# A change to a kernel

A Trainium2 kernel in Tile for eight cores. Each change is traced through the code before it is run; then its result is given, and at the end why.

## The inputs

From the reference program:

~~~python
D_MODEL = 1024
BATCH = 1
SEQ = 1024
DEPTH = 2
HEAD_DIM = 64
DIFF_HEADS = D_MODEL // (4 * HEAD_DIM)
FOX_HEADS = D_MODEL // (2 * HEAD_DIM)
DIFF_QK = DIFF_HEADS * 2 * HEAD_DIM
DIFF_V = DIFF_HEADS * 2 * HEAD_DIM
FOX_QK = FOX_HEADS * HEAD_DIM
FOX_V = FOX_HEADS * HEAD_DIM
ATTN_IN_SPLIT = (DIFF_QK, DIFF_QK, DIFF_V, FOX_QK, FOX_QK, FOX_V, FOX_HEADS)
ATTN_IN_WIDTH = sum(ATTN_IN_SPLIT)
ATTN_OUT_WIDTH = DIFF_V + FOX_V
Q_BLOCK = 128
FORGET_BIAS_INIT = 3.0
RNN_BLOCK_W = 128
RNN_WIDTH = (4 * D_MODEL // 3) // RNN_BLOCK_W * RNN_BLOCK_W
RNN_BLOCKS = RNN_WIDTH // RNN_BLOCK_W
CONV_WIDTH = 4
RG_C = 8.0
D_FF = 4 * D_MODEL
PLE_DIM = 256
N_ATTN_LAYERS = (DEPTH + 1) // 2
N_REC_LAYERS = DEPTH // 2
NORM_EPS = 1e-6
SUBLN_EPS = 1e-5
kernel_name = "hybrid_diff_fox_rglru_block"
~~~

## The kernel

This version passes the check below.

~~~python
import math
import numpy as np
import ml_dtypes
from concourse import mybir
import concourse.bass as bass
from concourse.libnrt import PhysicalAddress, get_dma_mask_from_physical, logical_to_physical_core_id
from concourse.kernels.custom_comms.operand import DstId, remote_transfer
BF = mybir.dt.bfloat16
F32 = mybir.dt.float32
ACT = mybir.ActivationFunctionType
ALU = mybir.AluOpType
AX = mybir.AxisListType
ET = mybir.EngineType
G8 = [list(range(8))]
NEG = -1.0e30
LAM0 = 0.8 - 0.6 * math.exp(0.0)
RING = 16
NENG = 8
def input_shard_spec():
    tok = ("core_a", "core_b", "hbm")
    return {"x": (None, tok, None), "p": (None, None, tok, None)}
def _phys(logical, node_id_4):
    return logical_to_physical_core_id(logical, node_id_4, trn_type="TRN2")
def _to_rank0(arm):
    rank = arm.logical % 8
    dst = _phys(arm.logical - rank, arm.node_id_4)
    free = get_dma_mask_from_physical(int(arm) % 128, dst)
    engines = [e for e in range(16) if free >> e & 1][:NENG]
    assert len(engines) == NENG, (arm, free)
    return rank, PhysicalAddress.from_phys(dst), sum(1 << e for e in engines)
def _tables():
    bf = ml_dtypes.bfloat16
    qi = np.arange(128)
    eye = np.eye(128, dtype=np.float32)
    maskN = np.where(qi[None, :] > qi[:, None], NEG, 0.0)
    cb = np.concatenate([eye, maskN, np.ones((128, 128))], axis=1).astype(bf)
    tri = (qi[:, None] <= qi[None, :]).astype(np.float32)
    cf = np.concatenate([tri, np.ones((128, 128)), eye], axis=1).astype(np.float32)
    pc = np.zeros((8, 128, 20), np.float32)
    aug = np.zeros((8, 12, 1024), np.float32)
    tpos = np.arange(1024)
    for r in range(8):
        pc[r, :, 0:8] = (np.arange(8) < r)[None, :]
        if r > 0:
            pc[r, :, 8 + r - 1] = 1.0
        pc[r, :, 16] = 1.0 if r == 0 else 0.0
        pc[r, :, 17] = 0.0 if r == 0 else 1.0
        sl = 2.0 ** (-8.0 * (r // 2 + 1) / 4)
        aug[r, 0:3] = 1.0
        aug[r, 3] = -sl * 128 * (tpos // 128)
        aug[r, 4] = -sl * (tpos % 128)
        aug[r, 6] = sl * 128 * (tpos // 128)
        aug[r, 7] = sl * (tpos % 128)
        aug[r, 9:12] = 1.0
    sel = np.zeros((10, 10, 128), np.float32)
    for n in range(10):
        sel[n, n] = 1.0
    return cb, cf, pc, aug.astype(bf), sel.reshape(10, 1280).astype(bf)
def kernel(tc, ins, outs):
    nc = tc.nc
    PS = bass.MemoryType.PSUM
    cb_np, cf_np, pc_np, aug_np, sel_np = _tables()
    t_cb = nc.inline_tensor(cb_np, name="cb_tab")
    t_cf = nc.inline_tensor(cf_np, name="cf_tab")
    t_pc = nc.inline_tensor(pc_np, name="pc_tab")
    t_aug = nc.inline_tensor(aug_np, name="aug_tab")
    t_sel = nc.inline_tensor(sel_np, name="sel_tab")
    pid = nc.sync.partition_id()
    with (
        tc.tile_pool(name="cst", bufs=1) as cst,
        tc.tile_pool(name="wst", bufs=RING) as wst,
        tc.tile_pool(name="psa", bufs=4, space=PS) as psa,
        tc.manual_schedule(engines={ET.PE, ET.Activation, ET.DVE, ET.Pool, ET.SP}),
    ):
        _body(tc, nc, ins, outs, cst, wst, psa, pid, t_cb, t_cf, t_pc, t_aug, t_sel)
def _body(tc, nc, ins, outs, cst, wst, psa, pid, t_cb, t_cf, t_pc, t_aug, t_sel):
    V_, S_, P_, T_ = nc.vector, nc.scalar, nc.gpsimd, nc.tensor
    dma = nc.sync.dma_start
    cnt = [0]
    def nm(s):
        cnt[0] += 1
        return f"{s}_{cnt[0]}"
    def pa(shape=(128, 512), dt=F32):
        return psa.tile(list(shape), dt, name=nm("pa"), tag="pa")
    def pb(dt=F32):
        return psb.tile([128, 1024], dt, name=nm("pb"), tag="pb")
    YS = [slice(0, 512), slice(512, 768), slice(768, 1024)]
    def ytiles():
        return [psf.tile([128, 512], F32, name=nm("y"), tag="y")[:, 0:sl.stop - sl.start] for sl in YS]
    def wtile(dt=BF):
        return wst.tile([128, 4096 if dt == BF else 2048], dt, name=nm("w"), tag="w")
    def load_rows(src, r0, nk, then=None):
        t = wtile()
        v = t[:, 0:nk * 1024].rearrange("p (k n) -> p k n", n=1024)
        s = src[r0:r0 + nk * 128, :].rearrange("(k p) n -> p k n", p=128)
        for k in range(nk):
            if k == 2 and then is not None:
                then()
            dma(out=v[:, k], in_=s[:, k])
        return v
    def load_cols(src, c0, n, then=None, at=4, t=None, ks=(0, 2, 4, 6)):
        t = wtile() if t is None else t
        v = t[:, 0:8 * n].rearrange("p (k n) -> p k n", n=n)
        s = src[:, c0:c0 + n].rearrange("(k p) n -> p k n", p=128)
        for k in ks:
            if k == at and then is not None:
                then()
            dma(out=v[:, k:k + 2], in_=s[:, k:k + 2])
        return v
    def exchange(i, out, in_, **pat):
        inc = cc.remote_dma_broadcast_einops(out, in_, remote_sem=cc.sems[i], **pat)
        cc.wait_inc(cc.sems[i], inc, acquire=[out])
    gscr = cst.tile([128, 8], BF, name="gscr")
    gscr32 = cst.tile([128, 1], F32, name="gscr32")
    def gate_loads(i, src):
        dma(out=gscr[:, i:i + 1] if src.dtype == BF else gscr32[:], in_=src)
    def filler(n, rhs):
        ps = pa()
        for _ in range(n):
            T_.matmul(ps[:], ident, rhs, start=True, stop=True)
    sA = tc.tile_pool(name="sA", bufs=1)
    sa = sA.__enter__()
    evD = sa.tile([128, 8, 128], BF, name="evD")
    evF = sa.tile([128, 8, 64], BF, name="evF")
    evH = cst.tile([128, 8, 30], BF, name="evH")
    evC = cst.tile([128, 8, 20], F32, name="evC")
    xgt = [wtile(), wtile()]
    xg = [xgt[j // 2][:, (j % 2) * 2048:(j % 2 + 1) * 2048].rearrange("p (r f) -> p r f", r=8) for j in range(4)]
    ccm = tc.collective(replica_groups=G8, shared_outs=xg + [evD[:], evF[:], evH[:], evC[:]], sems=8)
    cc = ccm.__enter__()
    wqk = sa.tile([128, 8, 256], BF, name="wqk")
    wv = sa.tile([128, 8, 193], BF, name="wv")
    def wcols(c0):
        return ins["attn_w_in"][0, :, c0].rearrange("(k p) n -> p k n", p=128)
    xo = cst.tile([128, 1024], BF, name="xo")
    cb = cst.tile([128, 384], BF, name="cb")
    ident, mN, onesb = cb[:, 0:128], cb[:, 128:256], cb[:, 256:384]
    prow0 = sa.tile([8, 128], BF, name="prow0")
    dma(out=xo[:], in_=ins["x"][0, :, :])
    dma(out=cb[:], in_=t_cb[:, :])
    dma(out=prow0[:], in_=ins["ln_mix_pre"][0, :].rearrange("(k p) -> k p", p=128))
    dma(out=wqk[:, :, 0:64], in_=wcols(bass.ds(pid * 64, 64)))
    dma(out=wqk[:, :, 64:128], in_=wcols(bass.ds(pid * 64 + 1536, 64)))
    dma(out=wqk[:, :, 128:192], in_=wcols(bass.ds(pid * 64 + 512, 64)))
    dma(out=wqk[:, :, 192:256], in_=wcols(bass.ds(pid * 64 + 2048, 64)))
    qTd = sa.tile([70, 1024], BF, name="qTd")
    kTd = sa.tile([70, 1024], BF, name="kTd")
    qTf = sa.tile([70, 1024], BF, name="qTf")
    kTf = sa.tile([70, 1024], BF, name="kTf")
    dma(out=qTd[64:70, :], in_=t_aug[bass.ds(pid, 1), 0:6, :].rearrange("o r t -> (o r) t"))
    dma(out=kTd[64:70, :], in_=t_aug[bass.ds(pid, 1), 6:12, :].rearrange("o r t -> (o r) t"))
    gbc = cst.tile([128, 6, 1024], BF, name="gbc")
    for i, (n, l) in enumerate([("ple_norm", 0), ("ple_norm", 1), ("ln_mix_post", 0), ("ln_mlp_post", 0), ("ln_mix_post", 1), ("ln_mlp_post", 1)]):
        dma(out=gbc[0:1, i, :], in_=ins[n][l:l + 1, :])
    mineX = [sa.tile([128, 256], BF, name=f"mineX{j}") for j in range(4)]
    S_.preload_act_table_set("natural_log_exp_and_others")
    eps6 = cst.tile([128, 1], F32, name="eps6")
    V_.memset(eps6[:], 1e-6)
    tiny = cst.tile([128, 1], F32, name="tiny")
    V_.memset(tiny[:], 1e-30)
    mhalf = cst.tile([128, 8], F32, name="mhalf")
    V_.memset(mhalf[:], -0.5)
    zeros8 = cst.tile([128, 8], F32, name="zeros8")
    V_.memset(zeros8[:], 0.0)
    kc = sa.tile([128, 8, 70], BF, name="kc")
    qc = sa.tile([128, 8, 70], BF, name="qc")
    P_.memset(kc[:], 0.0)
    P_.memset(qc[:], 0.0)
    P_.memset(kc[:, :, 67:70], 1.0)
    P_.memset(qc[:, :, 64:67], 1.0)
    junk = sa.tile([128, 1024], BF, name="junk", tag="jk")
    ss = sa.tile([128, 2], F32, name="ss")
    rs = sa.tile([128, 1], F32, name="rs")
    V = sa.tile([128, 8, 193], BF, name="V")
    z18 = sa.tile([128, 18], F32, name="z18")
    g0 = sa.tile([128, 8], F32, name="g0")
    S_.activation(junk[:, 0:512], xo[:, 0:512], ACT.Square, scale=1.0 / 32, accum_out=ss[:, 0:1])
    V_.scalar_tensor_tensor(junk[:, 512:1024], xo[:, 512:1024], 1.0 / 1024, xo[:, 512:1024], op0=ALU.mult, op1=ALU.mult, accum_out=ss[:, 1:2])
    V_.scalar_tensor_tensor(rs[:], ss[:, 0:1], 1e-6, ss[:, 1:2], op0=ALU.add, op1=ALU.add)
    P_.tensor_tensor(rs[:], rs[:], mhalf[:, 0:1], ALU.pow)
    pp0 = pa((128, 8), BF)
    T_.transpose(pp0[:], prow0[:], cb[0:8, 0:8])
    V_.tensor_copy(g0[:], pp0[:])
    filler(4, xo[:, 0:512])
    rsh = sa.tile([128, 1], BF, name="rsh")
    rsl = sa.tile([128, 1], F32, name="rsl")
    dgh = sa.tile([128, 128], BF, name="dgh")
    dgl = sa.tile([128, 128], BF, name="dgl")
    V_.tensor_copy(rsh[:], rs[:])
    V_.tensor_scalar(dgh[:], ident, rs[:], None, op0=ALU.mult)
    V_.tensor_tensor(rsl[:], rs[:], rsh[:], ALU.subtract)
    V_.tensor_scalar(dgl[:], ident, rsl[:], None, op0=ALU.mult)
    for j in range(4):
        hp = pa((128, 256))
        for i in range(2):
            k = 2 * j + i
            T_.matmul(hp[:, i * 128:(i + 1) * 128], xo[:, k * 128:(k + 1) * 128], dgh[:], start=(i == 0), stop=False)
            T_.matmul(hp[:, i * 128:(i + 1) * 128], xo[:, k * 128:(k + 1) * 128], dgl[:], start=False, stop=(i == 1))
        for i in range(2):
            k = 2 * j + i
            if j % 2 == 0:
                V_.tensor_scalar(mineX[j][:, i * 128:(i + 1) * 128], hp[:, i * 128:(i + 1) * 128], g0[:, k:k + 1], None, op0=ALU.mult)
            else:
                S_.mul(mineX[j][:, i * 128:(i + 1) * 128], hp[:, i * 128:(i + 1) * 128], g0[:, k:k + 1])
        exchange(j, xg[j], mineX[j][:], repeat="R p f -> S p R f")
    filler(4, xo[:, 0:512])
    for i in range(6):
        P_.partition_broadcast(gbc[:, i, :], gbc[0:1, i, :])
    P_.tensor_scalar(ss[:], ss[:], 1.0, 0.0, op0=ALU.mult, op1=ALU.add)
    gate_loads(0, mineX[3][:, 0:1])
    dma(out=wv[:, :, 64:65], in_=wcols(bass.ds(pid + 3072, 1)))
    dma(out=wv[:, :, 0:64], in_=wcols(bass.ds(pid * 64 + 2560, 64)))
    dma(out=wv[:, :, 65:193], in_=wcols(bass.ds((pid // 2) * 128 + 1024, 128)))
    def small0():
        dma(out=prow[0:8, :], in_=ins["ln_mix_pre"][1, :].rearrange("(k p) -> k p", p=128))
        dma(out=prow[16:32, :], in_=ins["ln_mlp_pre"][:, :].rearrange("l (k p) -> (l k) p", p=128))
        dma(out=prow[32:72, :], in_=ins["rec_conv_w"][0, :, :].rearrange("t (k p) -> (t k) p", p=128))
        dma(out=prow[72:82, :], in_=ins["rec_a_param"][0:1, :].rearrange("o (k p) -> (o k) p", p=128))
        dma(out=prow[82:83, :], in_=ins["diff_subln"][0:1, :])
        dma(out=prow[83:93, :], in_=ins["rec_conv_b"][0:1, :].rearrange("o (k p) -> (o k) p", p=128))
        dma(out=bfg[:], in_=ins["attn_b_forget"][0:1, bass.ds(pid, 1)].to_broadcast([128, 1]))
    prow = sa.tile([128, 128], BF, name="prow")
    V_.memset(prow[:], 0.0)
    bfg = sa.tile([128, 1], BF, name="bfg")
    wout = [load_rows(ins["attn_w_out"][0], 0, 4, small0), load_rows(ins["attn_w_out"][0], 512, 4)]
    cf = cst.tile([128, 384], F32, name="cf")
    dma(out=cf[:], in_=t_cf[:, :])
    tri32, ones32, id32 = cf[:, 0:128], cf[:, 128:256], cf[:, 256:384]
    wproj = wtile()[:].rearrange("p (l k n) -> p l k n", l=2, k=2)
    lqk = cst.tile([128, 4, 64], BF, name="lqk")
    pl = cst.tile([128, 2, 256], BF, name="pl")
    pcm = cst.tile([128, 20], F32, name="pcm")
    bias3 = cst.tile([128, 2, 128], BF, name="bias3")
    P_.memset(bias3[:], 0.0)
    sel = cst.tile([128, 10, 128], BF, name="sel")
    P_.memset(sel[:], 0.0)
    def small2():
        for i, n in enumerate(["diff_lambda_q1", "diff_lambda_k1", "diff_lambda_q2", "diff_lambda_k2"]):
            dma(out=lqk[:, i, :], in_=ins[n][0:1, :].to_broadcast([128, 64]))
    def small3():
        dma(out=pl[:], in_=ins["p"][:, 0, :, :].rearrange("l t c -> t l c"))
        dma(out=pcm[:], in_=t_pc[bass.ds(pid, 1), :, :].rearrange("o p f -> (o p) f"))
    def small4():
        for i, n in enumerate(["rec_bx", "rec_ba"]):
            dma(out=bias3[0:10, i, :], in_=ins[n][0, :].rearrange("(n p) -> n p", p=128))
        dma(out=sel[0:10, :, :], in_=t_sel[:, :].rearrange("r (n t) -> r n t", n=10))
    for l in range(2):
        dma(out=wproj[:, l], in_=ins["ple_w_proj"][l, :, :].rearrange("(k p) n -> p k n", p=128))
    qks = {}
    for qk in range(2):
        for half in range(2):
            qks[qk, half] = pa()
    for j in range(4):
        for qk in range(2):
            for i in range(2):
                for half in range(2):
                    T_.matmul(qks[qk, half][:].rearrange("p (r t) -> p r t", r=4), wqk[:, 2 * j + i, qk * 128:(qk + 1) * 128],
                              xg[j][:, half * 4:half * 4 + 4, i * 128:(i + 1) * 128], start=(j == 0 and i == 0), stop=(j == 3 and i == 1))
    def evac(eng, dst, qk, half, lo):
        o, i = dst[0:64, half * 512:half * 512 + 512], qks[qk, half][lo:lo + 64, :]
        if eng is S_:
            S_.mul(o, i, 0.125 if qk == 0 else 1.0)
        else:
            V_.tensor_scalar(o, i, 0.125 if qk == 0 else 1.0, None, op0=ALU.mult)
    sP = tc.tile_pool(name="sP", bufs=3)
    sp = sP.__enter__()
    psB = tc.tile_pool(name="psb", bufs=2, space=bass.MemoryType.PSUM)
    psb = psB.__enter__()
    zp = pb()
    def z_mm(j):
        for i in range(2):
            for tb in range(8):
                T_.matmul(zp[:, tb:tb + 1], xg[j][:, tb, i * 128:(i + 1) * 128], wv[:, 2 * j + i, 64:65],
                          start=(j == 0 and i == 0 and tb == 0), stop=(j == 3 and i == 1 and tb == 7))
    evac(V_, qTd, 0, 1, 0)
    evac(S_, qTd, 0, 0, 0)
    evac(V_, kTd, 1, 0, 0)
    evac(S_, kTd, 1, 1, 0)
    evac(V_, qTf, 0, 0, 64)
    evac(S_, kTf, 1, 0, 64)
    evac(V_, qTf, 0, 1, 64)
    evac(S_, kTf, 1, 1, 64)
    z_mm(0)
    z_mm(1)
    def v_x(tb):
        ps = pa()
        for k in range(8):
            T_.matmul(ps[:, 0:193], xg[k // 2][:, tb, (k % 2) * 128:(k % 2 + 1) * 128], wv[:, k, :], start=(k == 0), stop=(k == 7))
        S_.copy(V[:, tb, :], ps[:, 0:193])
        P_.memset(V[:, tb, 64:65], 1.0)
    pcol = cst.tile([128, 128], F32, name="pcol")
    g_mix1 = pcol[:, 0:8]
    g_mlp = [pcol[:, 16:24], pcol[:, 24:32]]
    bf32 = sa.tile([128, 1], F32, name="bf32")
    e18 = sa.tile([128, 18], F32, name="e18")
    def pcol_prep():
        pp = pa((128, 128), BF)
        T_.transpose(pp[:], prow[:], ident)
        V_.tensor_copy(pcol[:], pp[:])
        V_.tensor_copy(bf32[:], bfg[:])
    def fox_prep0():
        V_.tensor_scalar(z18[:, 0:8], zp[:, 0:8], bf32[:], None, op0=ALU.add)
        V_.tensor_copy(z18[:, 8:18], pcol[:, 72:82])
    def fox_ln():
        S_.activation(e18[:], z18[:], ACT.Abs)
        S_.activation(e18[:], e18[:], ACT.Exp, scale=-1.0)
        S_.activation(e18[:], e18[:], ACT.Ln, bias=1.0)
    lf = sa.tile([128, 18], F32, name="lf")
    ex = sa.tile([128, 8], F32, name="ex")
    cc32 = sa.tile([128, 8], F32, name="cc32")
    ls4 = cst.tile([128, 10], F32, name="ls4")
    def fox_prep1():
        V_.scalar_tensor_tensor(lf[:], z18[:], 0.0, e18[:], op0=ALU.min, op1=ALU.subtract)
        V_.tensor_scalar(ls4[:], lf[:, 8:18], 4.0, None, op0=ALU.mult)
        V_.memset(ex[:, 0:1], 0.0)
        V_.tensor_tensor_scan(ex[:, 1:8], lf[:, 0:7], zeros8[:, 0:7], 0.0, op0=ALU.add, op1=ALU.add)
        cps = pa((128, 8), F32)
        T_.matmul(cps[:], tri32, lf[:, 0:8], start=True, stop=False)
        T_.matmul(cps[:], ones32, ex[:], start=False, stop=True)
        return cps
    def fox_prep2(cps):
        V_.tensor_copy(cc32[:], cps[:])
        for i in range(3):
            P_.tensor_copy(qc[:, :, 67 + i], cc32[:])
            P_.tensor_scalar(kc[:, :, 64 + i], qc[:, :, 67 + i], -1.0, None, op0=ALU.mult)
            if i < 2:
                P_.tensor_tensor(cc32[:], cc32[:], qc[:, :, 67 + i], ALU.subtract)
    def fox_prep3(cols, dst, copy):
        rp = pa((128, 1024), BF)
        for b in range(8):
            T_.transpose(rp[0:70, b * 128:(b + 1) * 128], cols[:, b, :], ident)
        copy(dst[64:70, :], rp[64:70, :])
    mineD = sa.tile([128, 8, 128], BF, name="mineD")
    mineF = sa.tile([128, 8, 64], BF, name="mineF")
    db = sa.tile([128, 4, 128], BF, name="db")
    oT = sa.tile([128, 8, 128], BF, name="oT")
    blocks = [(0, i) for i in (7, 6, 0, 5, 1, 4, 2, 3)] + [(1, i) for i in range(7, -1, -1)]
    st = {}
    def a_nat(b):
        m, i = blocks[b]
        qT, kT = ((qTd, kTd), (qTf, kTf))[m]
        w = (i + 1) * 128
        q = qT[0:70, i * 128:(i + 1) * 128]
        sn = pb()
        for c in range(0, w, 512):
            e = min(c + 512, w)
            T_.matmul(sn[:, c:e], q, kT[0:70, c:e], start=True, stop=(e != w))
        T_.matmul(sn[:, w - 128:w], ident, mN, start=False, stop=True)
        nmx = sp.tile([128, 1], F32, name=nm("nmx"), tag="nmx")
        V_.tensor_reduce(nmx[:], sn[:, 0:w], axis=AX.X, op=ALU.max, negate=True)
        pN = sp.tile([128, 1024], BF, name=nm("pN"), tag="pN")
        S_.activation(pN[:, 0:w], sn[:, 0:w], ACT.Exp, bias=nmx[:])
        st[b] = (w, pN)
    def a_tr(b):
        w, pN = st[b]
        tT = pa((128, 1024), BF)
        for c in range(0, w, 128):
            T_.transpose(tT[:, c:c + 128], pN[:, c:c + 128], ident)
        pT = sp.tile([128, 1024], BF, name=nm("pT"), tag="pT", bufs=3)
        V_.tensor_copy(pT[:, 0:w], tT[:, 0:w])
        st[b] = (w, pT)
    def a_pv(b):
        m, i = blocks[b]
        w, pT = st.pop(b)
        c0, vw, sc, oc, mine = ((64, 129, 0, 1, mineD), (0, 65, 64, 0, mineF))[m]
        o = pa((128, 256), F32)
        for j in range(i + 1):
            T_.matmul(o[:, 0:vw], pT[:, j * 128:(j + 1) * 128], V[:, j, c0:c0 + vw], start=(j == 0), stop=(j == i))
        rc = sp.tile([128, 1], F32, name=nm("rc"), tag="rc")
        V_.reciprocal(rc[:], o[:, sc:sc + 1])
        S_.mul(mine[:, i, :], o[:, oc:oc + vw - 1], rc[:])
    nlam = cst.tile([128, 1], F32, name="nlam")
    sg8 = cst.tile([128, 1], F32, name="sg8")
    lt = sa.tile([128, 2, 64], F32, name="lt")
    lsum = sa.tile([128, 2], F32, name="lsum")
    def lam_prep(part):
        if part == 0:
            P_.tensor_tensor(lt[:], lqk[:, 0:4:2, :], lqk[:, 1:4:2, :], ALU.mult)
            P_.tensor_scalar(sg8[:], pcol[:, 82:83], 1.0 - LAM0, 0.0, op0=ALU.mult, op1=ALU.add)
        elif part == 1:
            V_.tensor_reduce(lsum[:], lt[:], axis=AX.X, op=ALU.add)
            S_.activation(lsum[:], lsum[:], ACT.Exp)
        else:
            V_.scalar_tensor_tensor(nlam[:], lsum[:, 1:2], -LAM0, lsum[:, 0:1], op0=ALU.add, op1=ALU.subtract)
    d32 = sa.tile([128, 4, 128], F32, name="d32")
    dsq = sa.tile([128, 4, 128], F32, name="dsq")
    dss = sa.tile([128, 4], F32, name="dss")
    def combine1():
        evv = evD[:].rearrange("p (h m) f -> p h m f", m=2)
        P_.tensor_scalar(d32[:], evv[:, :, 1, :], nlam[:], 0.0, op0=ALU.mult, op1=ALU.add)
        P_.tensor_tensor(d32[:], d32[:], evv[:, :, 0, :], ALU.add)
        P_.tensor_tensor(dsq[:], d32[:], d32[:], ALU.mult)
    def combine2():
        V_.tensor_reduce(dss[:], dsq[:], axis=AX.X, op=ALU.add)
        V_.tensor_scalar(dss[:], dss[:], 1.0 / 128, 1e-5, op0=ALU.mult, op1=ALU.add)
        P_.tensor_tensor(dss[:], dss[:], mhalf[:, 0:4], ALU.pow)
    def combine3():
        V_.tensor_tensor(db[:], d32[:], dss[:].unsqueeze(2).to_broadcast([128, 4, 128]), ALU.mult)
    cps = None
    pre0 = {}
    def load_mlp(l, c, up=None, dn=None):
        return load_cols(ins["mlp_w_up"][l], c * 512, 512, then=up), load_rows(ins["mlp_w_down"][l], c * 512, 4, then=dn)
    pre0[0] = load_mlp(0, 0, small2, small3)
    pre0[1] = load_mlp(0, 1, None, small4)
    t2 = wtile()
    load_cols(ins["mlp_w_up"][0], 1024, 512, t=t2, ks=(0, 2))
    for s in range(19):
        if s < 16:
            a_nat(s)
        if s == 0:
            z_mm(2)
            z_mm(3)
            pcol_prep()
            fox_prep0()
        for tb in range(3 * s, min(3 * s + 3, 8)):
            v_x(tb)
        if s == 1:
            fox_ln()
        if s == 2:
            cps = fox_prep1()
        if s == 3:
            fox_prep2(cps)
        if s == 5:
            fox_prep3(kc, kTf, V_.tensor_copy)
        if s == 6:
            fox_prep3(qc, qTf, S_.copy)
        if 2 <= s <= 17:
            a_tr(s - 2)
        if s >= 3:
            a_pv(s - 3)
        if s in (4, 8, 9):
            lam_prep((4, 8, 9).index(s))
        if s == 10:
            exchange(4, evD[:], mineD[:], rearrange="R P S F -> S P R F")
            gate_loads(1, mineD[:, 3, 0:1])
            combine1()
    def f_exchange():
        exchange(5, evF[:], mineF[:], rearrange="R P S F -> S P R F")
        gate_loads(2, mineF[:, 0, 0:1])
    wu2 = load_cols(ins["mlp_w_up"][0], 1024, 512, t=t2, ks=(4, 6))
    wd2 = load_rows(ins["mlp_w_down"][0], 1024, 4, then=f_exchange)
    pre0[2] = (wu2, wd2)
    psB.__exit__(None, None, None)
    psF = tc.tile_pool(name="psf", bufs=4, space=bass.MemoryType.PSUM)
    psf = psF.__enter__()
    ehs = {}
    def ple_a(l, pool):
        tp = pa((128, 256), BF)
        for k in range(2):
            T_.transpose(tp[:, k * 128:(k + 1) * 128], pl[:, l, k * 128:(k + 1) * 128], ident)
        pT2 = pool.tile([128, 256], BF, name=nm("plT"))
        V_.tensor_copy(pT2[:], tp[:])
        return pT2
    def ple_b(l, pool, pT2):
        ej = pool.tile([128, 1024], BF, name=nm("ej"), tag="jk")
        es = pool.tile([128, 2], F32, name=nm("es"))
        eps = [pa(), pa()]
        for hf in range(2):
            sl = slice(hf * 512, (hf + 1) * 512)
            for k in range(2):
                T_.matmul(eps[hf][:], pT2[:, k * 128:(k + 1) * 128], wproj[:, l, k, sl], start=(k == 0), stop=(k == 1))
            S_.activation(ej[:, sl], eps[hf][:], ACT.Square, scale=1.0 / 32, accum_out=es[:, hf:hf + 1])
        return eps, es
    def ple_c(l, eps, es):
        er = cst.tile([128, 1024], BF, name=nm("er"))
        r1 = cst.tile([128, 1], F32, name=nm("er1"))
        for hf in range(2):
            sl = slice(hf * 512, (hf + 1) * 512)
            V_.tensor_tensor(er[:, sl], eps[hf][:], gbc[:, l, sl], ALU.mult)
        V_.scalar_tensor_tensor(r1[:], es[:, 0:1], eps6[:], es[:, 1:2], op0=ALU.add, op1=ALU.add)
        P_.tensor_tensor(r1[:], r1[:], mhalf[:, 0:1], ALU.pow)
        ehs[l] = (er, r1)
    def ple_scale(l):
        er, r1 = ehs[l]
        V_.tensor_scalar(er[:], er[:], r1[:], 0.5, op0=ALU.mult, op1=ALU.mult)
    combine2()
    pT0 = ple_a(0, sa)
    combine3()
    filler(3, wout[0][:, 0, 0:512])
    tpf = pa((128, 512), BF)
    for k in range(4):
        T_.transpose(tpf[:, k * 128:(k + 1) * 128], evF[:, 2 * k:2 * k + 2, :].rearrange("p a b -> p (a b)"), ident)
    S_.copy(oT[:, 4:8, :], tpf[:].rearrange("p (k t) -> p k t", k=4))
    ep0 = ple_b(0, sa, pT0)
    m = ytiles()
    def out_half(hf, first, parts=(0, 1, 2)):
        for y, sl in [(m[i], YS[i]) for i in parts]:
            for k in range(4):
                T_.matmul(y, oT[:, 4 * hf + k, :], wout[hf][:, k, sl], start=(first and k == 0), stop=(not first and k == 3))
    ple_c(0, *ep0)
    out_half(1, True, (0,))
    tpd = pa((128, 512), BF)
    for k in range(4):
        T_.transpose(tpd[:, k * 128:(k + 1) * 128], db[:, k, :], ident)
    V_.tensor_scalar(oT[:, 0:4, :], tpd[:].rearrange("p (k t) -> p k t", k=4), sg8[:], None, op0=ALU.mult)
    out_half(1, True, (1, 2))
    out_half(0, False)
    sP.__exit__(None, None, None)
    sA.__exit__(None, None, None)
    sB = tc.tile_pool(name="sB", bufs=1)
    sb = sB.__enter__()
    class H:
        pass
    def evac_T(hT, tp, q, gain):
        dst = hT[:, 2 * q:2 * q + 2, :]
        src = tp[:].rearrange("p (k t) -> p k t", k=2)
        if gain is None:
            if q % 2 == 0:
                V_.tensor_copy(dst, src)
            else:
                S_.copy(dst, src)
        elif q % 2 == 0:
            V_.tensor_tensor(dst, src, gain[:, 2 * q:2 * q + 2].unsqueeze(2).to_broadcast([128, 2, 128]), ALU.mult)
        else:
            for k in range(2):
                S_.mul(hT[:, 2 * q + k, :], tp[:, k * 128:(k + 1) * 128], gain[:, 2 * q + k:2 * q + k + 1])
    def tr_q(hb, q):
        tp = pa((128, 256), BF)
        for k in range(2):
            kk = 2 * q + k
            T_.transpose(tp[:, k * 128:(k + 1) * 128], hb[:, kk * 128:(kk + 1) * 128], ident)
        return tp
    def post_norm(y, g, h, hb, epst, gain, warm=0, keep=True, bufs=None):
        hp = [pa(), pa()]
        for k in range(8):
            T_.matmul(hp[k // 4][:, (k % 4) * 128:(k % 4 + 1) * 128], hb[:, k * 128:(k + 1) * 128], ident, start=(k % 4 == 0), stop=False)
        if bufs is None:
            s3 = sb.tile([128, 3], F32, name=nm("s3"))
            r = sb.tile([128, 2], F32, name=nm("r"))
            jk = sb.tile([128, 1024], BF, name=nm("jk"), tag="jk")
            yg = sb.tile([128, 1024], BF, name=nm("yg"), tag="yg", bufs=2)
        else:
            s3, r, jk, yg = bufs
        def sq(i):
            S_.activation(jk[:, YS[i]], y[i], ACT.Square, scale=1.0 / 32, accum_out=s3[:, i:i + 1])
        def ym(i):
            V_.tensor_tensor(yg[:, YS[i]], y[i], g[:, YS[i]], ALU.mult)
        sq(0)
        ym(1)
        sq(1)
        ym(0)
        sq(2)
        V_.scalar_tensor_tensor(r[:, 0:1], s3[:, 0:1], epst, s3[:, 1:2], op0=ALU.add, op1=ALU.add)
        V_.tensor_tensor(r[:, 1:2], r[:, 0:1], s3[:, 2:3], ALU.add)
        P_.tensor_tensor(r[:, 1:2], r[:, 1:2], mhalf[:, 0:1], ALU.pow)
        ym(2)
        dr = sb.tile([128, 128], BF, name=nm("dr"), tag="dr", bufs=2)
        V_.tensor_scalar(dr[:], ident, r[:, 1:2], None, op0=ALU.mult)
        if warm:
            filler(warm, hb[:, 0:512])
        hT = sb.tile([128, 8, 128], BF, name=nm("hT"), tag="hT", bufs=2)
        for k in range(8):
            T_.matmul(hp[k // 4][:, (k % 4) * 128:(k % 4 + 1) * 128], yg[:, k * 128:(k + 1) * 128], dr[:], start=False, stop=(k % 4 == 3))
        for i in range(2):
            src = hp[0][:, i * 256:(i + 1) * 256].rearrange("p (k t) -> p k t", k=2)
            if gain is None:
                V_.tensor_copy(hT[:, 2 * i:2 * i + 2, :], src)
            else:
                V_.tensor_tensor(hT[:, 2 * i:2 * i + 2, :], src, gain[:, 2 * i:2 * i + 2].unsqueeze(2).to_broadcast([128, 2, 128]), ALU.mult)
        if gain is None:
            for i in range(2):
                S_.copy(hT[:, 4 + 2 * i:6 + 2 * i, :], hp[1][:, i * 256:(i + 1) * 256].rearrange("p (k t) -> p k t", k=2))
        else:
            for k in range(4):
                S_.mul(hT[:, 4 + k, :], hp[1][:, k * 128:(k + 1) * 128], gain[:, 4 + k:5 + k])
        hn = sb.tile([128, 1024], F32, name=nm("h"), tag="h", bufs=2)
        def part(sl):
            V_.scalar_tensor_tensor(hn[:, sl], yg[:, sl], r[:, 1:2], h[:, sl], op0=ALU.mult, op1=ALU.add)
            return hn[:, sl]
        if not keep:
            return None, hT, part
        part(slice(0, 1024))
        hbn = sb.tile([128, 1024], BF, name=nm("hb"), tag="hb", bufs=2)
        S_.copy(hbn[:], hn[:])
        return hbn, hT, hn
    def meansq(hb):
        v = sb.tile([128, 1], F32, name=nm("v"))
        jk = sb.tile([128, 1024], BF, name=nm("jk"), tag="jk")
        S_.activation(jk[:], hb[:], ACT.Square, scale=1.0 / 32, accum_out=v[:])
        V_.tensor_scalar(v[:], v[:], 1e-6, None, op0=ALU.add)
        return v
    def mlp(hb, hT, l, side, pre):
        f = ytiles()
        epsv = sb.tile([128, 1], F32, name=nm("epsv"))
        acts = {}
        def down(c, i):
            a, wd = acts[c]
            for j in range(4):
                T_.matmul(f[i], a[:, j * 128:(j + 1) * 128], wd[:, j, YS[i]], start=(c == 0 and j == 0), stop=(c == 7 and j == 3))
        for c in range(8):
            wu, wd = pre[c] if c in pre else load_mlp(l, c)
            a = sb.tile([128, 512], BF, name=nm("a"), tag="act", bufs=3)
            u = pa()
            for i in range(32):
                j, k = (i % 4, i // 4) if c == 0 else (i // 8, i % 8)
                T_.matmul(u[:, j * 128:(j + 1) * 128], wu[:, k, j * 128:(j + 1) * 128], hT[:, k, :], start=(i == 0), stop=(i == 31))
            r = sb.tile([128, 512], F32, name=nm("r"), tag="relu", bufs=2)
            S_.activation(r[:], u[:], ACT.Relu)
            V_.scalar_tensor_tensor(a[:], u[:], 0.0, r[:], op0=ALU.max, op1=ALU.mult)
            acts[c] = (a, wd)
            if c == 1:
                v = meansq(hb)
                V_.scalar_tensor_tensor(epsv[:], v[:], 1e-6, v[:], op0=ALU.mult, op1=ALU.mult)
            if 1 <= c <= 6:
                for i in range(3):
                    down(c - 1, i)
            side(c)
        for i in range(3):
            down(6, i)
            down(7, i)
        return f, epsv
    def ple(hT, he, l, cols, done, last=False):
        wg = [load_rows(ins["ple_w_gate"][l], 0, 4), load_rows(ins["ple_w_gate"][l], 512, 4)]
        ob = sb.tile([128, 1024], BF, name=nm("hb"), tag="hb", bufs=2)
        hn = sb.tile([128, 1024], F32, name=nm("h"), tag="h", bufs=2)
        hs = {0: he(cols[0])}
        for q, sl in enumerate(cols):
            z = pa((128, sl.stop - sl.start), F32)
            for k in range(8):
                T_.matmul(z[:], hT[:, k, :], wg[k // 4][:, k % 4, sl], start=(k == 0), stop=(k == 7))
            t = sb.tile([128, 512], F32, name=nm("t"), tag="relu", bufs=2)[:, 0:sl.stop - sl.start]
            S_.activation(t, z[:], ACT.Tanh, scale=0.5)
            V_.tensor_tensor(t, t, ehs[l][0][:, sl], ALU.mult)
            V_.tensor_tensor(ob[:, sl], t, hs[q], ALU.add)
            done(q, sl, ob)
            if not last:
                P_.tensor_tensor(hn[:, sl], t, hs[q], ALU.add)
            if q + 1 < len(cols):
                hs[q + 1] = he(cols[q + 1])
        if last:
            return ob, None
        return ob, hn
    nbuf = wtile()
    nsm = cst.tile([128, 5], F32, name="nsm")
    h1b, h1T, h1 = post_norm(m, gbc[:, 2, :], xo, xo, eps6[:], g_mlp[0], warm=5,
                             bufs=(nsm[:, 0:3], nsm[:, 3:5], nbuf[:, 0:1024], nbuf[:, 1024:2048]))
    diagw = wtile()[:].rearrange("p (i t) -> p i t", t=128)
    diagw2 = sb.tile([128, 8, 128], BF, name="diagw2")
    def dgw(i):
        return diagw[:, i, :] if i < 32 else diagw2[:, i - 32, :]
    warm = sb.tile([128, 1], F32, name="warm")
    W3 = sb.tile([128, 10, 3, 3], F32, name="W3")
    P_.memset(W3[:], 0.0)
    for i in range(3):
        for j in range(i, 3):
            P_.tensor_copy(W3[:, :, i, j], pcol[:, 32 + (j - i) * 10:42 + (j - i) * 10])
    hw = sb.tile([128, 10, 3, 4], F32, name="hw")
    for i in range(3):
        P_.tensor_copy(hw[:, :, i, 3], pcol[:, 83:93])
    p1 = {}
    def side0(c):
        if c == 0:
            ple_scale(0)
        if c == 6:
            S_.activation(warm[:], eps6[:], ACT.Tanh)
        if c == 3:
            p1["a"] = ple_a(1, sb)
        if c == 4:
            p1["b"] = ple_b(1, sb, p1["a"])
            ple_c(1, *p1["b"])
        if c == 5:
            ple_scale(1)
        for i in range(c * 5, c * 5 + 5):
            V_.tensor_scalar(dgw(i), ident, pcol[:, 32 + i:33 + i], None, op0=ALU.mult)
    def add_e(h, l):
        he = sb.tile([128, 1280], F32, name=nm("he"), tag="he", bufs=1)[:, 0:1024]
        V_.tensor_tensor(he[:], h[:], ehs[l][0][:], ALU.add)
        return he
    hes = {}
    def side0b(c):
        side0(c)
        if c == 2:
            hes[0] = add_e(h1, 0)
    f0, ev0 = mlp(h1b, h1T, 0, side0b, pre0)
    _, h2T, he0 = post_norm(f0, gbc[:, 3, :], hes[0], h1b, ev0[:], None, warm=3, keep=False)
    hT3 = sb.tile([128, 8, 128], BF, name="hT3", tag="hT", bufs=2)
    v4 = sb.tile([128, 4], F32, name="v4")
    rtp = {}
    def done0(q, sl, ob):
        if q >= 1:
            p0 = (q - 1) * 256
            S_.activation(jk3[:, p0:p0 + 256], ob[:, p0:p0 + 256], ACT.Square, scale=1.0 / 32, accum_out=v4[:, q - 1:q])
            rtp[q - 1] = tr_q(ob, q - 1)
            evac_T(hT3, rtp[q - 1], q - 1, g_mix1)
    jk3 = sb.tile([128, 1024], BF, name="jk3", tag="jk")
    h3b, h3 = ple(h2T, he0, 0, [slice(q * 256, (q + 1) * 256) for q in range(4)], done0)
    done0(4, None, h3b)
    rst = sb.tile([128, 1], F32, name="rst")
    V_.tensor_reduce(rst[:], v4[:], axis=AX.X, op=ALU.add)
    V_.tensor_scalar(rst[:], rst[:], 1e-6, None, op0=ALU.add)
    P_.tensor_tensor(rst[:], rst[:], mhalf[:, 0:1], ALU.pow)
    dg = sb.tile([128, 128], F32, name="dg")
    V_.tensor_scalar(dg[:], id32, rst[:], None, op0=ALU.mult)
    rb = sb.tile([128, 128], F32, name="rb")
    grp = [(0, 4), (4, 4), (8, 2)]
    w_in = ins["rec_w_in"][0]
    xr = sb.tile([128, 10, 131], BF, name="xr")
    P_.memset(xr[:, :, 0:3], 0.0)
    def rec_mm(c0, n0, nn, wu=None):
        if wu is None:
            wu = load_cols(w_in, c0 + n0 * 128, nn * 128)
        u = pa()
        order = [(j, k) for j in range(nn) for k in range(8)] if c0 + n0 != 1280 else [(j, k) for k in range(8) for j in range(nn)]
        for i, (j, k) in enumerate(order):
            T_.matmul(u[:, j * 128:(j + 1) * 128], wu[:, k, j * 128:(j + 1) * 128], hT3[:, k, :], start=(i == 0), stop=(i == len(order) - 1))
        return u[:, 0:nn * 128].rearrange("p (n t) -> p n t", n=nn)
    def rbv(nn):
        return rb[:].unsqueeze(1).to_broadcast([128, nn, 128])
    us = [rec_mm(1280, *grp[0])]
    rbp = pa((128, 128), F32)
    T_.matmul(rbp[:], ones32, dg[:], start=True, stop=True)
    V_.tensor_copy(rb[:], rbp[:])
    for i, (n0, nn) in enumerate(grp):
        u = us[0] if i == 0 else rec_mm(1280, n0, nn)
        V_.tensor_tensor(xr[:, n0:n0 + nn, 3:131], u, rbv(nn), ALU.mult)
    mineH = sb.tile([128, 30], BF, name="mineH")
    V_.tensor_copy(mineH[:].rearrange("p (n t) -> p n t", t=3), xr[:, :, 128:131])
    wgx = wtile()[:, 0:2560].rearrange("p (g n j) -> p g n j", g=2, n=10)
    dma(out=wgx[:, 0], in_=ins["rec_wx"][0].rearrange("n i j -> i n j"))
    dma(out=wgx[:, 1], in_=ins["rec_wa"][0].rearrange("n i j -> i n j"))
    wys = [load_cols(w_in, n0 * 128, nn * 128) for (n0, nn) in grp]
    def h_exchange():
        exchange(6, evH[:], mineH[:], repeat="R p f -> S p R f")
        gate_loads(3, mineH[:, 0:1])
    wro = [load_rows(ins["rec_w_out"][0], 0, 4, then=h_exchange), load_rows(ins["rec_w_out"][0], 512, 4), load_rows(ins["rec_w_out"][0], 1024, 2)]
    pre1 = {0: load_mlp(1, 0)}
    f5 = lambda: wtile(F32)[:, 0:1280].rearrange("p (n t) -> p n t", n=10)
    yz, tx, la, tl, aD = f5(), f5(), f5(), f5(), f5()
    ygel = sb.tile([128, 10, 128], BF, name="ygel")
    S_.activation(warm[:], eps6[:], ACT.Exp)
    yev = sb.tile([128, 1280], F32, name="yev", tag="he")[:].rearrange("p (n t) -> p n t", n=10)
    def ymm(i):
        return rec_mm(0, *grp[i], wys[i])
    def ybranch(i, u):
        n0, nn = grp[i]
        V_.tensor_tensor(yev[:, n0:n0 + nn, :], u, rbv(nn), ALU.mult)
    xc = sb.tile([128, 10, 128], BF, name="xc")
    cu = []
    for (n0, nn) in grp:
        u = pa()
        for j in range(nn):
            n = n0 + j
            o = u[:, j * 128:(j + 1) * 128]
            for t in range(4):
                T_.matmul(o, dgw(t * 10 + n), xr[:, n, t:t + 128], start=(t == 0), stop=(t == 3))
        cu.append(u[:, 0:nn * 128].rearrange("p (n t) -> p n t", n=nn))
    hsel = sb.tile([128, 30, 8], F32, name="hsel")
    halo = sb.tile([128, 10, 3], F32, name="halo")
    corr = sb.tile([128, 10, 3], F32, name="corr")
    def xc_out(i):
        n0, nn = grp[i]
        V_.tensor_tensor(xc[:, n0:n0 + nn, :], cu[i], pcol[:, 83 + n0:83 + n0 + nn].unsqueeze(2).to_broadcast([128, nn, 128]), ALU.add)
    xc_out(0)
    for j in range(4):
        S_.activation(xc[:, 4 + j, :], cu[1][:, j, :], ACT.Identity, bias=pcol[:, 87 + j:88 + j])
    V_.tensor_tensor(hsel[:], evH[:].rearrange("p r f -> p f r"), pcm[:, 8:16].unsqueeze(1).to_broadcast([128, 30, 8]), ALU.mult)
    V_.tensor_reduce(halo[:], hsel[:].rearrange("p (n t) r -> p n t r", t=3), axis=AX.X, op=ALU.add)
    xc_out(2)
    V_.tensor_tensor(hw[:, :, :, 0:3], halo[:].unsqueeze(2).to_broadcast([128, 10, 3, 3]), W3[:], ALU.mult)
    V_.tensor_reduce(corr[:], hw[:], axis=AX.X, op=ALU.add)
    for i, (n0, nn) in enumerate(grp):
        V_.tensor_tensor(xc[:, n0:n0 + nn, 0:3], cu[i][:, :, 0:3], corr[:, n0:n0 + nn, :], ALU.add)
    mineC = sb.tile([128, 20], F32, name="mineC")
    a0 = sb.tile([128, 10], F32, name="a0")
    sla = sb.tile([128, 10], F32, name="sla")
    gp = {}
    def gate_bias(gi, i):
        n0, nn = grp[i]
        gp[gi, i] = psf.tile([128, 512], F32, name=nm("y"), tag="y") if gi == 1 else pa()
        T_.matmul(gp[gi, i][:, 0:nn * 128], bias3[:, gi, :], sel[:, n0:n0 + nn, :].rearrange("p n t -> p (n t)"), start=True, stop=False)
    def gate(gi, i):
        n0, nn = grp[i]
        u = gp[gi, i]
        for j in range(nn):
            T_.matmul(u[:, j * 128:(j + 1) * 128], wgx[:, gi, n0 + j, :], xc[:, n0 + j, :], start=False, stop=(j == nn - 1))
        return u[:, 0:nn * 128].rearrange("p (n t) -> p n t", n=nn)
    gs = [slice(n0, n0 + nn) for (n0, nn) in grp]
    def flat(t, sl):
        return t[:, sl, :].rearrange("p n t -> p (n t)")
    def stage1(i):
        sl, nn = gs[i], grp[i][1]
        uv = gate(1, i)
        S_.activation(la[:, sl, :], uv, ACT.Tanh, scale=0.5)
        V_.scalar_tensor_tensor(la[:, sl, :], la[:, sl, :], 1.0, ls4[:, sl].unsqueeze(2).to_broadcast([128, nn, 128]), op0=ALU.add, op1=ALU.mult)
    def stage2(i):
        sl = gs[i]
        S_.activation(aD[:, sl, :], la[:, sl, :], ACT.Exp)
        S_.activation(tl[:, sl, :], la[:, sl, :], ACT.Tanh)
        P_.tensor_tensor(yz[:, sl, :], aD[:, sl, :], aD[:, sl, :], ALU.mult)
        P_.tensor_copy(a0[:, sl], aD[:, sl, 0])
        P_.memset(aD[:, sl, 0:1], 0.0)
    def stage3(i):
        sl = gs[i]
        V_.scalar_tensor_tensor(tl[:, sl, :], yz[:, sl, :], 1.0, tl[:, sl, :], op0=ALU.add, op1=ALU.mult)
    def stage4(i):
        sl = gs[i]
        gate_bias(0, i)
        uv = gate(0, i)
        S_.activation(tx[:, sl, :], uv, ACT.Tanh, scale=0.5)
    def stage5(i):
        sl = gs[i]
        V_.scalar_tensor_tensor(tx[:, sl, :], tx[:, sl, :], 1.0, xc[:, sl, :], op0=ALU.add, op1=ALU.mult)
    def suml(i):
        sl = gs[i]
        V_.tensor_reduce(sla[:, sl], la[:, sl, :], axis=AX.X, op=ALU.add)
    def first(i):
        sl = gs[i]
        P_.tensor_tensor(tl[:, sl, 0], tl[:, sl, 0], pcm[:, 17:18].to_broadcast([128, sl.stop - sl.start]), ALU.mult)
        P_.tensor_tensor(tl[:, sl, 0], tl[:, sl, 0], pcm[:, 16:17].to_broadcast([128, sl.stop - sl.start]), ALU.subtract)
    for i in range(3):
        gate_bias(1, i)
    ybranch(2, ymm(2))
    stage1(0)
    stage1(1)
    stage2(0)
    suml(0)
    stage1(2)
    suml(1)
    stage2(1)
    stage3(0)
    first(0)
    suml(2)
    stage2(2)
    stage4(0)
    stage4(1)
    stage4(2)
    S_.activation(mineC[:, 0:10], sla[:], ACT.Exp)
    P_.tensor_tensor(mineC[:, 0:10], mineC[:, 0:10], pcm[:, 17:18].to_broadcast([128, 10]), ALU.mult)
    stage3(1)
    first(1)
    stage5(0)
    stage3(2)
    first(2)
    stage5(1)
    stage5(2)
    yu = {i: ymm(i) for i in (0, 1)}
    hl = yz
    for sl in gs:
        S_.activation(tl[:, sl, :], tl[:, sl, :], ACT.Sqrt, scale=-0.25, bias=tiny[:])
    S_.activation(warm[:], eps6[:], ACT.Gelu_apprx_tanh)
    for i, sl in enumerate(gs):
        n0, nn = grp[i]
        (V_ if i == 0 else P_).tensor_tensor(tx[:, sl, :], tx[:, sl, :], tl[:, sl, :], ALU.mult)
        V_.tensor_tensor_scan(flat(hl, sl), flat(aD, sl), flat(tx, sl), 0.0, op0=ALU.mult, op1=ALU.add)
    V_.tensor_copy(mineC[:, 10:20], hl[:, :, 127])
    def c_exchange():
        exchange(7, evC[:], mineC[:], repeat="R p f -> S p R f")
        gate_loads(4, mineC[:, 10:11])
    wu1 = load_cols(ins["mlp_w_up"][1], 512, 512, then=c_exchange, at=6)
    pre1[1] = (wu1, load_rows(ins["mlp_w_down"][1], 512, 4))
    ybranch(0, yu[0])
    ybranch(1, yu[1])
    for sl in (gs[2], gs[0], gs[1]):
        S_.activation(ygel[:, sl, :], yev[:, sl, :], ACT.Gelu_apprx_tanh)
    filler(8, ygel[:, 0:4, :].rearrange("p n t -> p (n t)"))
    filler(4, ygel[:, 4:8, :].rearrange("p n t -> p (n t)"))
    hy = sb.tile([128, 10, 128], BF, name="hy")
    cAH = sb.tile([128, 20, 8], F32, name="cAH")
    car = sb.tile([128, 80], F32, name="car")
    csel = sb.tile([128, 10, 8], F32, name="csel")
    cx = sb.tile([128, 10], F32, name="cx")
    P_.tensor_tensor(csel[:], pcm[:, 8:16].unsqueeze(1).to_broadcast([128, 10, 8]), a0[:].unsqueeze(2).to_broadcast([128, 10, 8]), ALU.mult)
    V_.tensor_copy(cAH[:], evC[:].rearrange("p r n -> p n r"))
    V_.tensor_tensor_scan(car[:], cAH[:, 0:10, :].rearrange("p n r -> p (n r)"), cAH[:, 10:20, :].rearrange("p n r -> p (n r)"), 0.0, op0=ALU.mult, op1=ALU.add)
    V_.tensor_tensor(csel[:], car[:].rearrange("p (n r) -> p n r", r=8), csel[:], ALU.mult)
    V_.tensor_reduce(cx[:], csel[:], axis=AX.X, op=ALU.add)
    ccm.__exit__(None, None, None)
    m2 = ytiles()
    def rout(n, i):
        T_.matmul(m2[i], hy[:, n, :], wro[n // 4][:, n % 4, YS[i]], start=(n == 0), stop=(n == 9))
    V_.tensor_tensor(tx[:, :, 0], tx[:, :, 0], cx[:], ALU.add)
    for n0, nn in ((0, 2), (2, 3), (5, 3), (8, 2)):
        sl = slice(n0, n0 + nn)
        V_.tensor_tensor_scan(flat(hl, sl), flat(aD, sl), flat(tx, sl), 0.0, op0=ALU.mult, op1=ALU.add)
        V_.tensor_tensor(hy[:, sl, :], hl[:, sl, :], ygel[:, sl, :], ALU.mult)
        if n0 < 8:
            for n in range(n0, n0 + nn):
                for i in range(3):
                    rout(n, i)
    for i in range(3):
        for n in range(8, 10):
            rout(n, i)
    h4b, h4T, h4 = post_norm(m2, gbc[:, 4, :], h3, h3b, eps6[:], g_mlp[1], warm=5)
    evO = []
    OS = [slice(q * 256, (q + 1) * 256) for q in range(4)]
    def side1(c):
        if c == 2:
            hes[1] = add_e(h4, 1)
        if c in (5, 6):
            for q in range(2):
                w = OS[len(evO)].stop - OS[len(evO)].start
                evO.append(wtile()[:, 0:8 * w].rearrange("p (r f) -> p r f", r=8))
                P_.memset(evO[-1], 0.0)
    f1, ev1 = mlp(h4b, h4T, 1, side1, pre1)
    narm = 128 if all(_phys(c, 0) == _phys(c, 1) for c in range(128)) else 512
    with tc.collective(replica_groups=G8, shared_outs=evO, sems=4) as cc:
        _, h5T, he1 = post_norm(f1, gbc[:, 5, :], hes[1], h4b, ev1[:], None, warm=3, keep=False)
        ob, _ = ple(h5T, he1, 1, OS, lambda q, sl, ob: None, last=True)
        for arm in tc.SwitchCoreId([ET.Pool], n=narm):
            rank, pa0, engines = _to_rank0(arm)
            if rank == 0:
                cc.wait_entry_barrier(synchronizes=evO)
                for q in range(4):
                    cc.wait_inc(cc.sems[q], 7 * NENG, acquire=[evO[q]])
            else:
                for q, sl in enumerate(OS):
                    cc.remote_dma_fused([remote_transfer(dst_ids=[DstId(rid=pa0.rid, pnc=pa0.pnc)], dma_engine_mask=engines,
                                                         remote_sem=cc.sems[q].sem, src=ob[:, sl], dst=evO[q][:, rank, :])])
        with tc.If(pid == 0):
            def own(hf):
                dma(out=outs[0][0, 0:128, hf * 512:hf * 512 + 512], in_=ob[:, hf * 512:hf * 512 + 512])
            own(0)
            for q, sl in enumerate(OS):
                dma(out=outs[0][0, 128:1024, sl].rearrange("(r p) f -> p r f", p=128), in_=evO[q][:, 1:8, :])
                if q == 2:
                    own(1)
    sB.__exit__(None, None, None)
    psF.__exit__(None, None, None)
~~~

## The check

Each version is built for the chip and then run in the instruction-level simulator with its race detector on. The run must end, and the outputs must be finite and agree with the reference within bounds. A version can fail by a data race, a semaphore race, a deadlock, NaN or inf, wrong values, a read of memory that it has not written, or a refusal by the build. The simulator fills memory that was never written with NaN and refuses most reads of bytes that still belong to an earlier tile. Tile gives a tile its slot at its first write; tiles of one tag take their slots in the order in which the code first writes them, while other ready work may be reordered; a deadlock over slots is found when the kernel is built.

## Change 1, to the kernel above

~~~diff
--- before.py
+++ after.py
@@ -66,14 +66,15 @@
     t_aug = nc.inline_tensor(aug_np, name="aug_tab")
     t_sel = nc.inline_tensor(sel_np, name="sel_tab")
     pid = nc.sync.partition_id()
+    pidv = nc.vector.partition_id()
     with (
         tc.tile_pool(name="cst", bufs=1) as cst,
         tc.tile_pool(name="wst", bufs=RING) as wst,
         tc.tile_pool(name="psa", bufs=4, space=PS) as psa,
         tc.manual_schedule(engines={ET.PE, ET.Activation, ET.DVE, ET.Pool, ET.SP}),
     ):
-        _body(tc, nc, ins, outs, cst, wst, psa, pid, t_cb, t_cf, t_pc, t_aug, t_sel)
-def _body(tc, nc, ins, outs, cst, wst, psa, pid, t_cb, t_cf, t_pc, t_aug, t_sel):
+        _body(tc, nc, ins, outs, cst, wst, psa, pid, pidv, t_cb, t_cf, t_pc, t_aug, t_sel)
+def _body(tc, nc, ins, outs, cst, wst, psa, pid, pidv, t_cb, t_cf, t_pc, t_aug, t_sel):
     V_, S_, P_, T_ = nc.vector, nc.scalar, nc.gpsimd, nc.tensor
     dma = nc.sync.dma_start
     cnt = [0]
@@ -84,7 +85,7 @@
         return psa.tile(list(shape), dt, name=nm("pa"), tag="pa")
     def pb(dt=F32):
         return psb.tile([128, 1024], dt, name=nm("pb"), tag="pb")
-    YS = [slice(0, 512), slice(512, 768), slice(768, 1024)]
+    YS = [slice(0, 512), slice(512, 896), slice(896, 1024)]
     def ytiles():
         return [psf.tile([128, 512], F32, name=nm("y"), tag="y")[:, 0:sl.stop - sl.start] for sl in YS]
     def wtile(dt=BF):
@@ -520,7 +521,7 @@
             kk = 2 * q + k
             T_.transpose(tp[:, k * 128:(k + 1) * 128], hb[:, kk * 128:(kk + 1) * 128], ident)
         return tp
-    def post_norm(y, g, h, hb, epst, gain, warm=0, keep=True, bufs=None):
+    def post_norm(y, g, h, hb, epst, gain, warm=0, keep=True, bufs=None, vsq=False):
         hp = [pa(), pa()]
         for k in range(8):
             T_.matmul(hp[k // 4][:, (k % 4) * 128:(k % 4 + 1) * 128], hb[:, k * 128:(k + 1) * 128], ident, start=(k % 4 == 0), stop=False)
@@ -536,13 +537,16 @@
         def ym(i):
             V_.tensor_tensor(yg[:, YS[i]], y[i], g[:, YS[i]], ALU.mult)
         sq(0)
-        ym(1)
+        ym(0)
         sq(1)
-        ym(0)
-        sq(2)
+        if vsq:
+            V_.scalar_tensor_tensor(jk[:, YS[2]], y[2], 1.0 / 1024, y[2], op0=ALU.mult, op1=ALU.mult, accum_out=s3[:, 2:3])
+        else:
+            sq(2)
         V_.scalar_tensor_tensor(r[:, 0:1], s3[:, 0:1], epst, s3[:, 1:2], op0=ALU.add, op1=ALU.add)
         V_.tensor_tensor(r[:, 1:2], r[:, 0:1], s3[:, 2:3], ALU.add)
         P_.tensor_tensor(r[:, 1:2], r[:, 1:2], mhalf[:, 0:1], ALU.pow)
+        ym(1)
         ym(2)
         dr = sb.tile([128, 128], BF, name=nm("dr"), tag="dr", bufs=2)
         V_.tensor_scalar(dr[:], ident, r[:, 1:2], None, op0=ALU.mult)
@@ -809,12 +813,11 @@
         P_.tensor_tensor(tl[:, sl, 0], tl[:, sl, 0], pcm[:, 16:17].to_broadcast([128, sl.stop - sl.start]), ALU.subtract)
     for i in range(3):
         gate_bias(1, i)
-    ybranch(2, ymm(2))
     stage1(0)
     stage1(1)
+    stage1(2)
     stage2(0)
     suml(0)
-    stage1(2)
     suml(1)
     stage2(1)
     stage3(0)
@@ -833,7 +836,7 @@
     first(2)
     stage5(1)
     stage5(2)
-    yu = {i: ymm(i) for i in (0, 1)}
+    yu = {i: ymm(i) for i in range(3)}
     hl = yz
     for sl in gs:
         S_.activation(tl[:, sl, :], tl[:, sl, :], ACT.Sqrt, scale=-0.25, bias=tiny[:])
@@ -850,20 +853,20 @@
     pre1[1] = (wu1, load_rows(ins["mlp_w_down"][1], 512, 4))
     ybranch(0, yu[0])
     ybranch(1, yu[1])
-    for sl in (gs[2], gs[0], gs[1]):
+    ybranch(2, yu[2])
+    for sl in gs:
         S_.activation(ygel[:, sl, :], yev[:, sl, :], ACT.Gelu_apprx_tanh)
     filler(8, ygel[:, 0:4, :].rearrange("p n t -> p (n t)"))
     filler(4, ygel[:, 4:8, :].rearrange("p n t -> p (n t)"))
     hy = sb.tile([128, 10, 128], BF, name="hy")
+    car = sb.tile([128, 81], F32, name="car")
+    cx = sb.tile([128, 10], F32, name="cx")
+    V_.memset(car[:, 0:1], 0.0)
+    P_.tensor_tensor(a0[:], a0[:], pcm[:, 17:18].to_broadcast([128, 10]), ALU.mult)
     cAH = sb.tile([128, 20, 8], F32, name="cAH")
-    car = sb.tile([128, 80], F32, name="car")
-    csel = sb.tile([128, 10, 8], F32, name="csel")
-    cx = sb.tile([128, 10], F32, name="cx")
-    P_.tensor_tensor(csel[:], pcm[:, 8:16].unsqueeze(1).to_broadcast([128, 10, 8]), a0[:].unsqueeze(2).to_broadcast([128, 10, 8]), ALU.mult)
     V_.tensor_copy(cAH[:], evC[:].rearrange("p r n -> p n r"))
-    V_.tensor_tensor_scan(car[:], cAH[:, 0:10, :].rearrange("p n r -> p (n r)"), cAH[:, 10:20, :].rearrange("p n r -> p (n r)"), 0.0, op0=ALU.mult, op1=ALU.add)
-    V_.tensor_tensor(csel[:], car[:].rearrange("p (n r) -> p n r", r=8), csel[:], ALU.mult)
-    V_.tensor_reduce(cx[:], csel[:], axis=AX.X, op=ALU.add)
+    V_.tensor_tensor_scan(car[:, 1:81], cAH[:, 0:10, :].rearrange("p n r -> p (n r)"), cAH[:, 10:20, :].rearrange("p n r -> p (n r)"), 0.0, op0=ALU.mult, op1=ALU.add)
+    V_.tensor_tensor(cx[:], car[:, 0:80].rearrange("p (n r) -> p n r", r=8)[:, :, bass.ds(pidv, 1)].rearrange("p n o -> p (n o)"), a0[:], ALU.mult)
     ccm.__exit__(None, None, None)
     m2 = ytiles()
     def rout(n, i):
@@ -880,7 +883,7 @@
     for i in range(3):
         for n in range(8, 10):
             rout(n, i)
-    h4b, h4T, h4 = post_norm(m2, gbc[:, 4, :], h3, h3b, eps6[:], g_mlp[1], warm=5)
+    h4b, h4T, h4 = post_norm(m2, gbc[:, 4, :], h3, h3b, eps6[:], g_mlp[1], warm=5, vsq=True)
     evO = []
     OS = [slice(q * 256, (q + 1) * 256) for q in range(4)]
     def side1(c):
~~~

### Trace

1. The diff, in order:
   - `pidv = nc.vector.partition_id()` is added and passed to `_body`.
   - `YS` becomes widths 512, 384, 128. It touches the "y" PSUM tiles, `yg` and `jk`.
   - `post_norm` gets `vsq`. `ym(0)` now follows `sq(0)` and `ym(1)` moves after the pow. With `vsq`, the square of `y[2]` runs on VectorE.
   - `ybranch(2, ymm(2))` leaves its early place, and `stage1(2)` moves before `stage2(0)`. This touches tags "pa" and "he", and `la`.
   - `yu` holds three "pa" tiles, `ybranch(2)` comes last, and the Gelu order is `gs`.
   - The carry is rebuilt with `car` of 81 columns, `a0` masked by `pcm[:, 17:18]`, and a register-indexed read giving `cx`.
   - The call on `m2` sets `vsq=True`.

2. Widths. Is every column covered once? 0:512, 512:896 and 896:1024 sum to 1024. Each `ytiles()` entry is its own [128,512] F32 tile of 2048 bytes, one bank. The matmul outputs are 512, 384 and 128 columns wide. `down`, `rout` and `out_half` each raise start at the first k and stop at the last, in a bank they alone own. `wd[:, j, YS[i]]` and `wro[...][..., YS[i]]` stay inside 1024. The split is sound.

3. Order in `post_norm`. Can `sq(0)` on ScalarE and `ym(0)` on VectorE meet in one bank? Both read `y[0]`, and the Trainium skill's PSUM page says even reads by two engines collide in the same bank and quadrant. These are tracked accesses to one tile, so the pair is serialized. `sq(1)` touches another bank meanwhile. `ym(1)` and `ym(2)` come before the matmuls that read `yg`, and `dr` is written before them too. `ym(1)` is a later reader of `y[1]` than `sq(1)`, again ordered by the tile's tracking. No value changes.

4. "pa" slots, four of them. First writes run: cu0, cu1, cu2, gate g0, g1, g2, y0, y1, y2, filler, filler.
   - g0 takes the fourth slot.
   - g1 and g2 need cu0 and cu1, released by `xc_out`, the Identity activations and the `corr` adds, all issued earlier.
   - y0 takes the cu2 slot. y1 and y2 wait for the Tanh reads of g0 and g1 in `stage4`, which need neither y tile.
   - With y0 to y2 held, one slot remains for the filler, and the three `ybranch` calls precede the fillers.
   
   There is no cycle.

5. Tag "y" has four slots. The three gate(1) tiles are read by the Tanh of `stage1(0)`, `stage1(1)` and `stage1(2)`. `m2` then needs three slots: one free plus released ones. On ScalarE the order is now Tanh 0, 1, 2, then `stage2(0)`. `gate(1,2)` needs `xc` group 2, written earlier by `xc_out(2)` and the `corr` loop. `suml(2)` still follows `stage1(2)`. This is clean.

6. Ring slots. `wys[2]` now lives until `ymm(2)` after `stage4`. From `wgx` on, the ring tiles are wgx, three wys, three wro, two pre1 and five F32 tiles: 14. `wu1` and the next down tile make 16, so they displace only tiles from before `wgx`, such as the finished `rec_mm(1280)` weights. The SP queue does not need `wys[2]` freed before the c exchange. Later chunks reuse it only after `ymm(2)`, which waits on none of those loads.

7. `yev` (tag "he", one buffer). Its first write is now `ybranch(0)`. The earlier `he` tile was last read by `ple`, and `add_e(h4, 1)` comes later. The Gelu calls in `gs` order each read a slice already written. `hT3` is read by `ymm` before the next "hT" writer, which is in `post_norm`.

8. Carry arithmetic. Scan output (n, r) lands in `car[1 + 8n + r]`. Reading `car[8n + pid]` yields the state after rank pid-1.
   - pid 1, n 0: `car[1]`, the state after rank 0.
   - pid 7, n 9: `car[79]`, the state after rank 6, inside 0:80.
   - pid 0: `car[8n]` is zero or the previous group's end, finite, and it is multiplied by `a0` times 0.
   
   Rank 0's A is zero because `mineC` was multiplied by `pcm[:, 17:18]`, so each n restarts. `car[:, 0:1]` is set by the memset. `a0` is written in `stage2` on Pool and masked on Pool, with `cx` after it through tracked tiles. The old one-hot sum gives the same number.

9. Form of the indexed read. `bass.ds(pidv, 1)` uses a VectorE value on a VectorE instruction, the right engine. The view has n with step 8 and a last dim of size 1, then `"p n o -> p (n o)"`. Does the merge hold with steps 8 and 1? It holds if a size-1 dim is dropped; the lines deciding that are not printed. This is a small uncertainty.

10. The VectorE square: `V_.scalar_tensor_tensor(jk[:, YS[2]], y[2], 1.0 / 1024, y[2], ... accum_out=s3[:, 2:3])`. The scale is right: 1/1024 equals (1/32) squared. Where do the operands live? `y` is `m2`, from `psf.tile`, so in PSUM. Both tensor inputs are therefore in PSUM. The skill's PSUM page states that a VectorE instruction may take at most one tensor input from PSUM, and that trn2 reads the second as zeros without an error. Being the same tile twice is not among its exceptions. The older use of this form, on `xo`, had both inputs in SBUF, and `mlp` pairs `u` with the SBUF tile `r`. Nothing printed copies `y[2]` to SBUF first.

11. Consequence. If the rule is checked at build, the kernel is refused. If the instruction ran as on the chip, `s3[:, 2:3]` would be 0 and the mean square would lose 128 of 1024 columns. `r` would then be high by about sqrt(8/7), or 7 percent, in the second mix norm. If neither is modelled, the value is right. The other writers of `s3` and `jk` use disjoint columns.

12. Weighing. Slots, carry and reordering hold. The illegal operand pair is present on every schedule and every core, and is met when the instruction is built, before any wrong number could appear. The merge in step 9 would fail at the same stage. The forecast is a refusal by the build, with wrong values from the zeroed input as second choice.

Verdict before the run: the build refuses it (chance of passing: 27 in 100).

### Result

The version was refused by the build.

~~~text
AssertionError: scalar_tensor_tensor: in0 and in1 cannot both be in PSUM; an instruction reads at most one non-scalar input from PSUM (copy one to SBUF first)
~~~

## Why change 1 failed

Another version passed the same check. Against the failing version:

~~~diff
--- before.py
+++ after.py
@@ -521,7 +521,7 @@
             kk = 2 * q + k
             T_.transpose(tp[:, k * 128:(k + 1) * 128], hb[:, kk * 128:(kk + 1) * 128], ident)
         return tp
-    def post_norm(y, g, h, hb, epst, gain, warm=0, keep=True, bufs=None, vsq=False):
+    def post_norm(y, g, h, hb, epst, gain, warm=0, keep=True, bufs=None):
         hp = [pa(), pa()]
         for k in range(8):
             T_.matmul(hp[k // 4][:, (k % 4) * 128:(k % 4 + 1) * 128], hb[:, k * 128:(k + 1) * 128], ident, start=(k % 4 == 0), stop=False)
@@ -539,10 +539,7 @@
         sq(0)
         ym(0)
         sq(1)
-        if vsq:
-            V_.scalar_tensor_tensor(jk[:, YS[2]], y[2], 1.0 / 1024, y[2], op0=ALU.mult, op1=ALU.mult, accum_out=s3[:, 2:3])
-        else:
-            sq(2)
+        sq(2)
         V_.scalar_tensor_tensor(r[:, 0:1], s3[:, 0:1], epst, s3[:, 1:2], op0=ALU.add, op1=ALU.add)
         V_.tensor_tensor(r[:, 1:2], r[:, 0:1], s3[:, 2:3], ALU.add)
         P_.tensor_tensor(r[:, 1:2], r[:, 1:2], mhalf[:, 0:1], ALU.pow)
@@ -883,7 +880,7 @@
     for i in range(3):
         for n in range(8, 10):
             rout(n, i)
-    h4b, h4T, h4 = post_norm(m2, gbc[:, 4, :], h3, h3b, eps6[:], g_mlp[1], warm=5, vsq=True)
+    h4b, h4T, h4 = post_norm(m2, gbc[:, 4, :], h3, h3b, eps6[:], g_mlp[1], warm=5)
     evO = []
     OS = [slice(q * 256, (q + 1) * 256) for q in range(4)]
     def side1(c):
~~~

The change adds, under `vsq`, `V_.scalar_tensor_tensor(jk[:, YS[2]], y[2], 1.0 / 1024, y[2], ... accum_out=s3[:, 2:3])`. The call on `m2` passes `vsq=True`. `m2` comes from `ytiles()`, which takes its tiles from `psf`, a pool opened with `space=bass.MemoryType.PSUM`. So in0 and in1 are the same PSUM slice, of 128 columns, and the instruction has two non-scalar inputs from PSUM.

The message states the rule: at most one such input may come from PSUM. The PSUM page of the Trainium skill states the same for VectorE, and its exceptions (pointer scalars, two MATCH pairs) do not cover naming one tile twice. The check depends only on the operands' memory, so no order of events matters.

The repair drops the `vsq` parameter, its branch and the argument, and leaves `sq(2)`: `S_.activation(jk[:, YS[i]], y[i], ACT.Square, scale=1.0 / 32, accum_out=...)`. That has one tensor input and the same factor, since (1/32) squared is 1/1024. The illegal pair is gone, so this is a cure and does not merely silence the check. The first kernel uses the same two-input square on `xo`, which lives in `cst`, in SBUF; that memory protects it there.

On a chip. The build refuses this version, so no program exists and nothing reaches a chip.

The trace in hindsight. The forecast was right. Step 10 decided it: it traced `y` to `psf.tile` and applied the limit of one PSUM tensor input. 

The repaired version passed with the new `YS` widths, the reordered `ym` calls, three `yu` tiles, the 81-column `car` and `bass.ds(pidv, 1)` all kept. That settles the doubt of step 9, which rested on builder lines not printed: the view and its merge are accepted. It also bears out steps 2 to 8 for the check. Step 11 left open whether the builder enforces the rule; the message shows that it does. The wrong-value path in that step was not run.

To carry over. When a square or product moves from ScalarE to a two-input VectorE instruction, trace both tensor inputs to their pools; one PSUM slice given as in0 and in1 counts as two PSUM inputs.
